# A change to a kernel

A Trainium2 kernel in raw Bass. Each change is traced through the code before it is run; then its result is given, and at the end why.

## The inputs

From the reference program:

~~~python
D_MODEL = 1024
BATCH = 1
SEQ = 256
DEPTH = 2
DEC_BATCH = 8
DEC_SEQ = 4
PAST_LEN = 256
PAGE_SIZE = 128
HEAD_DIM = 64
N_HEADS_A = 8
N_KV_A = 2
N_IDX_HEADS = 4
D_IDX = 64
IDX_TOPK_MAX = 256
N_HEADS_B = 8
N_KV_B = 2
MOBA_BLOCK = 256
MOBA_TOPK_MAX = 3
N_GROUPS = 4
EXPERTS_PER_GROUP = 8
N_EXPERTS = N_GROUPS * EXPERTS_PER_GROUP
D_EXPERT = 256
TOPK_IN_GROUP = 2
MOE_ROW_BLOCK = 128
ROPE_THETA = 10000.0
RMS_EPS = 1e-6
Q_BLOCK_DSA = 128
Q_BLOCK_MOBA = 32
WIDTH_A = N_HEADS_A * HEAD_DIM
KV_WIDTH_A = N_KV_A * HEAD_DIM
WIDTH_B = N_HEADS_B * HEAD_DIM
KV_WIDTH_B = N_KV_B * HEAD_DIM
IN_SPLITS = (WIDTH_A, KV_WIDTH_A, KV_WIDTH_A, N_IDX_HEADS * D_IDX, D_IDX, N_IDX_HEADS,
             WIDTH_B, KV_WIDTH_B, KV_WIDTH_B, D_MODEL, D_MODEL)
D_IN = sum(IN_SPLITS)
kernel_name = 'dsa_moba_hier_moe_decoder_step'
~~~

The reference program's inputs, by name, type and shape:

~~~text
x_prompt: float32 [1, 256, 1024]
x_sample: float32 [8, 4, 1024]
c_prompt: float32 [1, 1024]
c_sample: float32 [8, 1024]
cache_k_a: float32 [2, 20, 128, 2, 64]
cache_v_a: float32 [2, 20, 128, 2, 64]
cache_idx_k: float32 [2, 20, 128, 64]
cache_k_b: float32 [2, 20, 128, 2, 64]
cache_v_b: float32 [2, 20, 128, 2, 64]
page_table: int32 [8, 2]
w_ada: float32 [2, 1024, 6144]
b_ada: float32 [2, 6144]
g_mix: float32 [2, 1024]
w_in: float32 [2, 1024, 3908]
w_proj_a: float32 [2, 512, 1024]
w_proj_b: float32 [2, 512, 1024]
w_out: float32 [2, 1024, 1024]
g_ffn: float32 [2, 1024]
w_router_group: float32 [2, 1024, 4]
b_router_group: float32 [2, 4]
w_router_expert: float32 [2, 1024, 32]
b_router_expert: float32 [2, 32]
w_exp_gate: float32 [2, 32, 1024, 256]
w_exp_up: float32 [2, 32, 1024, 256]
w_exp_down: float32 [2, 32, 256, 1024]
g_final: float32 [1024]
~~~

## The kernel

This version passes the check below. Parts that the changes do not touch are left out, as marked.

~~~python
from contextlib import ExitStack
import concourse.bass as bass
import numpy as np
from concourse import mybir
F32 = mybir.dt.float32
I32 = mybir.dt.int32
ALU = mybir.AluOpType
ACT = mybir.ActivationFunctionType
AX = mybir.AxisListType.X
D = 1024
DEPTH = 2
NP, NB, TS = 256, 8, 4
NS = NB * TS
T = NP + NS
# ... lines 15 to 19 left out
N_EXP, D_EXP, N_GRP = 32, 256, 4
KEEP_P, KEEP_S = 64, 65
EPS = 1e-6
SCALE = HD ** -0.5
OFF = -1.0e30
KD = D // 128
NCOND = 1 + NB
NMOD = 6 * KD
SH1, SC1, GT1, SH2, SC2, GT2 = (i * KD for i in range(6))
# ... lines 29 to 32 left out
P_MOD0 = 0
# ... lines 34 to 36 left out
TB = T // 3
SLOTS = 2 * T
BLK = 32
MAXBLK = T // BLK
SLOTP = SLOTS + BLK
SB = [(i * 128, min(128, SLOTS - i * 128)) for i in range((SLOTS + 127) // 128)]
C_ID, C_ROT, C_ONE, C_LOW, C_SUM, C_ROW = (i * 128 for i in range(6))
# ... lines 44 to 50 left out
C_END = C_REV + T
S_WR = 0
S_GM = S_WR + KD * 36
S_GF = S_GM + KD
S_BA = S_GF + KD
S_BR = S_BA + NMOD
S_END = S_BR + 36
CHUNKS = ["qi0", "qi1", "ki", "ka", "kb"] + [f"qa{i}" for i in range(4)] + [f"qb{i}" for i in range(4)]
UNITS = [("b", 0, 0), ("b", 0, 1), ("b", 1, 0), ("b", 1, 1), ("b", 2, 0),
         ("a", 0, 0), ("a", 0, 1), ("a", 1, 0), ("a", 1, 1), ("a", 2, 0)]
# ... lines 61 to 68 stand in the diff
    late = CHUNKS[5:]
    for i, c in enumerate(late):
        jobs += [f"p.{c}"] + ([f"r.{late[i - 1]}"] if i else [])
    jobs += ["r.qb3"]
    for i in range(len(UNITS) + 1):
# ... lines 74 to 82 left out
        if i:
            jobs += [f"o{i - 1}"]
# ... lines 85 to 99 stand in the diff
NBANK = 4
def stream():
# ... lines 102 to 108 left out
STREAM = stream()
AT = {entry: i for i, entry in enumerate(STREAM)}
# ... lines 111 to 117 stand in the diff
    def __init__(self, full, drained, psum):
        self.full, self.drained, self.psum = full, drained, psum
        self.place = {job: (i % NBANK, i // NBANK) for i, job in enumerate(PLAN)}
    def ap(self, l, name):
        return self.psum[self.place[l, name][0]][:, :]
# ... lines 123 to 125 left out
    def wait_full(self, eng, l, name):
        b, i = self.place[l, name]
        eng.wait_ge(self.full[b], i + 1)
    def wait_drained(self, eng, l, name):
        b, i = self.place[l, name]
        eng.wait_ge(self.drained[b], i + 2)
    def filled(self, ins, l, name):
        ins.then_inc(self.full[self.place[l, name][0]], 1)
    def done(self, ins, l, name):
        ins.then_inc(self.drained[self.place[l, name][0]], 1)
class Signal:
    def __init__(self, sem, per, ahead=0):
        self.sem, self.ahead, self.n, self.l = sem, ahead, 0, 0
        self.per = per if isinstance(per, tuple) else (per,) * DEPTH
    def begin(self, l):
        assert l == 0 or self.n == self.per[l - 1], (self.sem.name, self.n)
        self.l, self.n = l, 0
    def up(self, ins):
        self.n += 1
        assert self.n <= self.per[self.l], (self.sem.name, self.n)
        ins.then_inc(self.sem, 1)
    def wait(self, eng, l, n=None):
        n = self.per[l] if n is None else n
        eng.wait_ge(self.sem, sum(self.per[:l]) + n + self.ahead)
    def wait_so_far(self, eng, l):
        assert l == self.l
        self.wait(eng, l, self.n)
def begin(l, *signals):
    for signal in signals:
        signal.begin(l)
def bc(ap, shape):
    return ap.to_broadcast(shape)
def decoder_trunk(nc, wstream, small, consts, pages, page_table, x_in, c_in, gfin,
                  y_out, ka_out, kb_out, ki_out, vp_out, vs_out):
    with ExitStack() as ctx:
        def sb(name, shape, dt=F32):
            return ctx.enter_context(nc.sbuf_tensor(name, shape, dt))
        def sem(name):
            return ctx.enter_context(nc.semaphore(name))
# ... lines 165 to 167 left out
        mod = sb("mod", [128, NMOD, NCOND])
        gsc = sb("gsc", [128, 2, KD, NCOND])
        sc = sb("sc", [128, KD, 32])
        sm = sb("sm", [128, DEPTH, S_END])
        cs = sb("cs", [128, C_END])
        gf = sb("gf", [128, KD])
        rms = sb("rms", [128, T])
# ... lines 175 to 186 left out
        dest = sb("dest", [128, 12, 3])
        cnt = sb("cnt", [128, 4, N_EXP])
# ... lines 189 to 194 stand in the diff
            n = int(np.prod(shape))
            a = work[:, at:at + n]
# ... lines 197 to 202 left out
        q.update(ki=ki[:, :], ka=ka[:, :], kb=kb[:, :])
# ... lines 204 to 207 left out
        probsT = carve(17984, 2, 512)
        probsN = carve(19008, 256)
# ... lines 210 to 216 stand in the diff
        xsort = carve(0, KD, SLOTP)
        squared = carve(0, KD, T)
# ... lines 219 to 223 left out
        hrow = carve(10240, 3, D)
# ... lines 225 to 229 left out
        sel = carve(13312, 3, SLOTS)
        iota = carve(18208, SLOTS)
        rt = [carve(7552 + i * 128, 128) for i in range(10)]
        P = [ctx.enter_context(nc.psum_tensor(f"ps{i}", [128, 512], F32)) for i in range(8)]
        pgu, pgut, py, pzs = P[4:]
        banks = Banks([sem(f"full{b}") for b in range(NBANK)], [sem(f"drained{b}") for b in range(NBANK)], P[:NBANK])
        w_in = [sem(f"w_in{s}") for s in range(RING)]
        w_free = sem("w_free")
# ... lines 238 to 242 left out
        pages2_in = sem("pages2_in")
        rows_out = sem("rows_out")
# ... lines 245 to 250 stand in the diff
        summed, silu_done, hdn_ready = sem("summed"), sem("silu_done"), sem("hdn_ready")
        y_done, y_kept = sem("y_done"), sem("y_kept")
# ... lines 253 to 256 left out
        mods = Signal(sem("mods"), (3, 1))
        sq = Signal(sem("sq"), 2 * KD, KD)
        ss = Signal(sem("ss"), 2, 1)
        mean = Signal(sem("mean"), 2)
# ... lines 261 to 269 stand in the diff
        ix = Signal(sem("ix"), IX)
        soft = Signal(sem("soft"), sum(SOFT))
        exps = Signal(sem("exps"), sum(EXPS))
        merged = Signal(sem("merged"), 8)
        xmix = Signal(sem("xmix"), 8)
        route = Signal(sem("route"), ROUTE)
        rexp = Signal(sem("rexp"), 2)
        iotas = Signal(sem("iotas"), 2)
        xmoe = Signal(sem("xmoe"), 1)
        sqs = Signal(sem("sqs"), 1)
        xtmp = Signal(sem("xtmp"), 10)
        zp = Signal(sem("zp"), 8)
        xtmp4 = Signal(sem("xtmp4"), 3)
# ... lines 283 to 285 left out
        ident = cs[:, C_ID:C_ID + 128]
        ones = cs[:, C_ONE:C_ONE + 128]
        cos, sin = cs[:, C_COS:C_COS + T], cs[:, C_SIN:C_SIN + T]
        cbias = [cs[:, C_CB0:C_CB0 + 128], cs[:, C_CB1:C_CB1 + 256], cs[:, C_SM:C_SM + T]]
        def hold(eng, count):
            eng.reg_alu(count, count, 0, ALU.max)
        def diag(t, rows0, rows, at=0, width=16):
# ... lines 293 to 296 left out
        def by_seq(ap, n):
            return ap.rearrange("p k (b t) -> p k b t", t=TS)
        @block.sync
        def _(sp):
            sp.dma_start(sc[:, :, :], c_in).then_inc(cond_in, 16)
            sp.dma_start(x[:, :, :], x_in).then_inc(start_in, 16)
            sp.dma_start(cs[:, :], consts).then_inc(start_in, 16)
            for i, (l, pair) in enumerate(STREAM):
                if i >= RING:
                    sp.wait_ge(w_free, i - RING + 1)
                sp.dma_start(ring[:, i % RING, :], wstream[l * PAIRS + pair]).then_inc(w_in[i % RING], 16)
        @block.gpsimd
        def _(g):
# ... lines 310 to 316 left out
            for i in range(1, 4):
                part = within_slots[i * BLK:(i + 1) * BLK, :]
                nc.gpsimd.tensor_scalar(part, part, -1.0 * i * BLK, None, ALU.add).then_inc(slots_made, 1)
                g.wait_ge(slots_made, i + 1)
            g.sem_inc(cosed.sem, 1)
            g.wait_ge(zeroed, 4)
            def step(signal, ins):
                signal.up(ins)
                signal.wait_so_far(g, l)
            seen = g.alloc_register("pool_blocks")
            g.reg_mov(seen, 0)
            for l in range(DEPTH):
                g.dma_start(sm[:, l, :], small[l]).then_inc(small_in, 16)
# ... lines 330 to 336 stand in the diff
                            page = g.value_load(ptab[0:1, b * PAGES + p:b * PAGES + p + 1], min_val=0, max_val=POOL - 1)
                            src = pages[bass.ds(page + l * POOL, 1), :, w0 * 128:(w0 + n) * 128]
                            g.dma_start(pg[:, b, 0:n, p * PAGE:(p + 1) * PAGE],
                                        src.rearrange("o p (n k) -> p (o n) k", n=n)).then_inc(s, 16)
                if l == 0:
                    g.wait_ge(w_free, KD - 1)
                else:
                    xmoe.wait(g, l - 1)
                load_pages(0, 3, pages1_in)
                for i, c in enumerate(CHUNKS):
                    banks.wait_drained(g, l, f"p.{c}")
                    if i >= 2:
                        roped.wait(g, l, i - 1)
                    else:
                        roped.wait(g, l, 0)
                    step(cosed, nc.gpsimd.tensor_tensor(ropecos[i % 2], q[c], cos, ALU.mult))
                    if c == "kb":
                        for n in range(NIDX):
                            k, p0 = n // 2, (n % 2) * HD
                            roped.wait(g, l, 2)
# ... lines 357 to 359 left out
                for br in "ba":
                    roped.wait(g, l)
# ... lines 362 to 371 left out
                for m in range(1, KD - 1):
                    sq.wait(g, l, m + 1)
                    step(sq_added, nc.gpsimd.tensor_tensor(sq_sum, sqt[0] if m == 1 else sq_sum, sqt[m % 2], ALU.add))
                xmix.wait(g, l)
# ... lines 376 to 381 stand in the diff
                        banks.wait_drained(g, l, f"x{k}.{hf}")
                hold(g, seen)
                with g.Fori(0, N_EXP) as e:
                    first = g.value_load(table[0:1, 0, bass.ds(e, 1)], min_val=0, max_val=SLOTS)
                    nblk = g.value_load(table[0:1, 1, bass.ds(e, 1)], min_val=1, max_val=MAXBLK)
                    with g.Fori(0, nblk) as b:
# ... lines 388 to 390 left out
                        nc.gpsimd.tensor_copy(xs[:, :, :], xsort[:, :, bass.ds(at, BLK)]).then_inc(x_staged, 1)
# ... lines 392 to 394 left out
        def _(pe):
            mm = nc.tensor.matmul
# ... lines 397 to 401 left out
            seen = pe.alloc_register("pe_blocks")
# ... lines 403 to 407 left out
            for k in range(KD):
                pe.wait_ge(sq.sem, k + 1)
                last = add_square(k)
            last.then_inc(ss.sem, 1)
            pe.wait_ge(silu_c, 1)
# ... lines 413 to 419 stand in the diff
                    return ring[:, i % RING, :]
                def job(name):
                    assert PLAN[len(issued)] == (l, name), (PLAN[len(issued)], name)
                    issued.append(name)
                    banks.wait_free(pe, l, name)
                    return banks.ap(l, name)
# ... lines 426 to 431 left out
                def free_after(name):
                    used_up.append(name)
                def free_used():
                    while used_up:
                        banks.wait_full(pe, l, used_up.pop(0))
                        pe.sem_inc(w_free, 1)
                def filled(ins, name):
                    banks.filled(ins, l, name)
                    free_used()
                def squares(m, n0):
                    if m:
                        sq.wait(pe, l, n0 + m)
# ... lines 444 to 446 left out
                def modulation(r, of, name):
                    ps = job(name)
                    for k in range(KD):
                        w = weights((P_MOD0, P_MOD1, P_MOD2)[r] + k, of)
                        for c in range(4):
                            last = mm(ps[32 * c:32 * c + 32, :], sc[:, k, :], w[:, c * 512:(c + 1) * 512],
                                      start=(k == 0), stop=(k == KD - 1), skip_group_check=True)
# ... lines 454 to 464 stand in the diff
                if l == 0:
                    modulation(0, 0, "mod0")
                    turn_modulation("mod0", "mt0")
                def project(c, w, t):
                    ps = job(f"p.{c}")
                    for k in range(KD):
                        if c == "qi0" and l:
                            normed.wait(pe, l, k + 1)
                        elif c == "qi0" and k % 2:
                            norm1.wait(pe, l, 4 + (k + 1) // 2)
                        elif c == "qi0":
                            normed.wait(pe, l, k // 2 + 1)
# ... lines 477 to 594 left out
                def turn_jobs(u):
# ... lines 596 to 606 left out
                    else:
                        s = s[:, 0:2 * T].rearrange("p (g k) -> p g k", g=2)
                        ps = job(f"t{u}.0")
                        soft.wait(pe, l, soft_end(u))
# ... lines 611 to 642 left out
                for i in range(len(UNITS) + 1):
# ... lines 644 to 650 left out
                        turn_jobs(i - 1)
# ... lines 652 to 658 stand in the diff
                        if m == 0 and half == 0:
                            banks.wait_drained(pe, l, f"o{len(UNITS) - 1}")
                        last = dense(ps[:, 0:T], w, lambda k: yT[:, 4 * half + k, :], k0=4 * half, n=4)
# ... lines 662 to 667 stand in the diff
                    if m == 0:
                        merged.wait(pe, l)
# ... lines 670 to 731 stand in the diff
                        route.wait(pe, l)
                    filled(mm(ps[:, 0:T], cs[0:4, C_ONE:C_ONE + 128], rows4[0:4, i, :], start=True, stop=True), f"bc{i}")
                zbanks = [banks.psum[b] for b in range(NBANK)] + [pzs]
                for i in range(4):
                    banks.wait_drained(pe, l, f"bc{i}")
# ... lines 737 to 778 left out
                with pe.Fori(0, N_EXP * 3 // RING) as er:
                    for j in range(RING // 3):
# ... lines 781 to 793 left out
                        pe.wait_ge(y_done, pe.snap(seen, min_val=1, max_val=200) + l)
                        pe.sem_inc(w_free, 3)
# ... lines 796 to 799 left out
                pe.sem_inc(w_free, 1)
# ... lines 801 to 805 left out
                for m in range(KD):
                    sq.wait(pe, l, KD + m + 1)
                    mm(pgu[:, 0:NP], ones, squared[:, m, 0:NP], start=(m == 0), stop=(m == KD - 1))
                sqs.wait(pe, l)
# ... lines 810 to 814 left out
        def _(a):
# ... lines 816 to 820 left out
            act(sc[:, :, :], sc[:, :, :], ACT.Silu).then_inc(silu_c, 1)
            a.wait_ge(start_in, 16 * 2)
            for k in range(KD):
                act(h[:, k, :], x[:, k, :], ACT.Square).then_inc(sq.sem, 1)
            seen = a.alloc_register("act_blocks")
            a.reg_mov(seen, 0)
            for l in range(DEPTH):
# ... lines 828 to 836 stand in the diff
                            banks.wait_full(a, l, name)
# ... lines 838 to 845 stand in the diff
                    for k in range(0, KD, 2):
                        normed.up(act(h[:, k, 0:NP], h[:, k, 0:NP], ACT.Identity, scale=gsc[:, 0, k, 0:1], bias=mod[:, SH1 + k, 0:1]))
                else:
                    for k in range(KD):
                        norm1.wait(a, l, 4 + k + 1)
                        normed.up(act(h[:, k, 0:NP], h[:, k, 0:NP], ACT.Identity, bias=mod[:, SH1 + k, 0:1]))
                def raw(c):
# ... lines 853 to 875 left out
                for i in range(len(UNITS) + 1):
# ... lines 877 to 886 left out
                    if i < len(UNITS):
                        soft.wait(a, l, soft_end(i) - SOFT[i] + 2)
# ... lines 889 to 904 left out
                    if i == 6:
                        roped.wait(a, l)
                        banks.wait_drained(a, l, "v0")
                        banks.wait_drained(a, l, "v1")
                        banks.wait_drained(a, l, "v2")
# ... lines 910 to 938 stand in the diff
                with a.Fori(0, N_EXP) as e:
                    nblk = a.value_load(table[0:1, 1, bass.ds(e, 1)], min_val=1, max_val=MAXBLK)
                    with a.Fori(0, nblk) as b:
                        n = a.snap(seen, min_val=0, max_val=200)
                        a.wait_ge(gu_done, n + 2)
                        act(gu, pgu[:, :], ACT.Copy).then_inc(gu_kept, 1)
# ... lines 945 to 949 left out
                act(gu[:, 0:256], pzs[:, 0:256], ACT.Copy).then_inc(zs_kept, 1)
                for k in range(KD):
                    zp.wait(a, l, k + 1)
                    sq.up(act(squared[:, k, 0:NP], x[:, k, 0:NP], ACT.Square))
                xmoe.wait(a, l)
# ... lines 955 to 957 left out
            act(rms[:, :], rms[:, :], ACT.Sqrt).then_inc(final_rt, 1)
# ... lines 959 to 962 left out
            a.wait_ge(rows_out, DEPTH * 16 * 5)
        @block.vector
        def _(d):
            V = nc.vector
            d.sem_inc(roped.sem, 1)
            d.sem_inc(y_kept, 1)
# ... lines 969 to 987 stand in the diff
                    shape = [128, 4, 4, NCOND]
# ... lines 989 to 995 left out
                def gain(which, of, g0, s0):
# ... lines 997 to 1003 stand in the diff
                    add_bias(0, 0, "mt0")
                    gain(0, 0, S_GM, SC1)
                    norm1.wait_so_far(d, l)
# ... lines 1007 to 1009 left out
                norm1.wait_so_far(d, l)
# ... lines 1011 to 1017 left out
                def rope(c):
                    banks.wait_full(d, l, f"r.{c}")
                    ps = banks.ap(l, f"r.{c}")[:, 0:T]
                    roped.wait_so_far(d, l)
# ... lines 1022 to 1024 left out
                    cosed.wait(d, l, i + 1)
                    roped.up(V.tensor_tensor(q[c], ropecos[i % 2], rot, ALU.add))
                def step(ins):
                    ix.up(ins)
                    ix.wait_so_far(d, l)
# ... lines 1030 to 1077 left out
                for u, (br, tb, pair) in enumerate(UNITS):
# ... lines 1079 to 1092 left out
                    if u:
                        soft.wait_so_far(d, l)
                    soft.up(V.tensor_reduce(stat[:, 0, 0:n], s, AX, ALU.max))
                    soft.wait_so_far(d, l)
# ... lines 1097 to 1100 left out
                    exps.wait(d, l, sum(EXPS[:u + 1]))
                    soft.up(V.reciprocal(stat[:, 3, 0:n], stat[:, 2, 0:n]))
                    soft.wait_so_far(d, l)
                    for j in range(n):
                        soft.up(V.tensor_scalar(s[:, j, :], s[:, j, :], stat[:, 3, j:j + 1], None, ALU.mult))
                    if u == len(UNITS) - 2:
# ... lines 1107 to 1112 stand in the diff
                        banks.wait_full(d, l, f"y{c}{m}")
                        gm = gate[:, 8 * half + m, :]
# ... lines 1115 to 1118 left out
                def add_gated(name, m, gt, signal):
# ... lines 1120 to 1127 left out
                    xtmp.wait_so_far(d, l)
                    signal.up(V.tensor_tensor(x[:, m, NP:T], x[:, m, NP:T], rms[:, 0:NS], ALU.add))
                tmp4 = rms[:, 0:NS].rearrange("p (b t) -> p b t", t=TS)
# ... lines 1131 to 1146 stand in the diff
                def trio(i):
                    return dest[0:TB, i, :]
                def spread(ap, n):
                    return bc(ap.unsqueeze(2), [TB, 3, n])
                def first_best(vals, best, out, n, tmp):
# ... lines 1152 to 1155 left out
                    r(V.tensor_reduce(trio(4), out, AX, ALU.max))
                    r(V.tensor_tensor(out, out, spread(trio(4), n), ALU.is_equal))
# ... lines 1158 to 1167 stand in the diff
                for tb in range(3):
                    route.up(V.tensor_tensor(le4[:, tb], lg[:, tb, 4:36].rearrange("p (g e) -> p g e", g=N_GRP),
                                             bc(g4[:, tb, :].unsqueeze(2), [TB, N_GRP, 8]), ALU.add))
                route.wait_so_far(d, l)
                first_best(le, trio(1), hot1, N_EXP, d32)
                r(V.scalar_tensor_tensor(tmp32, hot1, 3.0 * OFF, le, ALU.mult, ALU.add))
                first_best(tmp32, trio(2), hot2, N_EXP, d32)
                r(V.tensor_tensor(hot, hot1, hot2, ALU.add))
# ... lines 1176 to 1186 stand in the diff
                for i, oh in ((9, hot1), (10, hot2)):
# ... lines 1188 to 1200 stand in the diff
                    r(V.scalar_tensor_tensor(cnt[0:1, 2, :], cnt[0:1, 0, :], n * BLK + 0.5, cnt[0:1, 2, :], ALU.is_ge, ALU.add))
                r(V.tensor_copy(table[:, 1, 0:N_EXP], cnt[0:1, 2, :]))
                r(V.tensor_copy(table[:, 1, N_EXP:N_EXP + 1], cs[0:1, C_ONE:C_ONE + 1]))
                rexp.wait(d, l, 1)
                r(V.tensor_reduce(trio(3), e4, AX, ALU.add))
                rexp.wait(d, l)
# ... lines 1207 to 1217 left out
                banks.wait_full(d, l, "rows")
                for i in range(4):
                    ins = V.tensor_scalar(rows4[0:4, i, :], banks.ap(l, "rows")[0:4, 0:T], ident[0:4, i:i + 1], None, ALU.mult)
# ... lines 1221 to 1223 left out
                banks.wait_drained(d, l, "rows")
                xtmp4.wait_so_far(d, l)
# ... lines 1226 to 1230 left out
                for i in range(4):
                    banks.wait_drained(d, l, f"bc{i}")
                hold(d, seen)
                with d.Fori(0, N_EXP) as e:
                    nblk = d.value_load(table[0:1, 1, bass.ds(e, 1)], min_val=1, max_val=MAXBLK)
                    with d.Fori(0, nblk) as b:
                        n = d.snap(seen, min_val=0, max_val=200)
                        d.wait_ge(gut_done, n + 1)
                        V.tensor_reduce(gusum, pgut[:, :].rearrange("p (i c s) -> p i s c", i=4, c=4), AX, ALU.add).then_inc(summed, 1)
                        at = d.snap(e * MAXBLK + b, min_val=0, max_val=N_EXP * MAXBLK - 1)
                        d.wait_ge(comb_ready, n + 1)
                        for i in range(2):
                            V.scalar_tensor_tensor(hit[i], drow[:, 2 + i, :], slot[:, bass.ds(at, 1)], drow[:, i, :],
                                                   ALU.is_equal, ALU.mult).then_inc(hits, 1)
# ... lines 1245 to 1307 left out
def kernel(x_prompt, x_sample, c_prompt, c_sample, cache_k_a, cache_v_a, cache_idx_k, cache_k_b, cache_v_b,
# ... lines 1309 to 1327 left out
    for l in range(DEPTH):
# ... lines 1329 to 1341 left out
        for m in range(8):
            part = slice(m * 128, (m + 1) * 128)
# ... lines 1344 to 1354 left out
    sm = np.zeros((DEPTH, 128, S_END), np.float32)
# ... lines 1356 to 1382 left out
    def rows(a):
# ... lines 1384 to 1394 left out
~~~

## The check

Each version is built for the chip and then run in the instruction-level simulator with its race detector on. The run must end, and the outputs must be finite and agree with the reference within bounds. A version can fail by a data race, a semaphore race, a deadlock, NaN or inf, wrong values, a read of memory that it has not written, or a refusal by the build. The simulator fills memory that was never written with NaN and refuses most reads of bytes that still belong to an earlier tile.

## Change 1, to the kernel above

~~~diff
--- before.py
+++ after.py
@@ -61,8 +61,11 @@
 def turned(u):
     return 1 if UNITS[u][1] == 0 else 2
 BETWEEN = [[f"g{n}"] for n in range(16)] + [["mod1"], ["mt1"], ["mod2"], [], ["mt2"], []]
-ROWS_AT = 2
-NEXT_AT = 5
+GATHERS = [(k, hf) for hf in range(2) for k in range(KD)]
+TURNS = (0, 2, 4, 1, 3, 5)
+ROWS_AT = 4
+NEXT_AT = 10
+NEXT_EARLY = 6
 def plan(l):
     jobs = (["mod0", "mt0"] if l == 0 else []) + ["p.qi0", "p.qi1", "r.qi0", "p.ki", "r.qi1", "wi", "r.ki", "p.ka", "p.kb", "r.ka",
             "wrow", "L0.0", "L0.1", "L1.0", "L1.1", "Ls", "r.kb", "v0", "v1", "v2", "score"]
@@ -85,15 +88,13 @@
     for m in range(KD):
         jobs += [f"ya{m}", f"yb{m}"]
     jobs += [f"out{m}" for m in range(KD)]
-    if l + 1 < DEPTH:
-        jobs += ["next"]
-    jobs += ["router", "h0", "logits"] + [f"h{n}" for n in range(1, 6)] + ["rank"]
-    for k in range(KD):
-        if k == ROWS_AT:
+    jobs += ["rank"] + [f"h{n}" for n in TURNS]
+    for i, (k, hf) in enumerate(GATHERS):
+        if i == ROWS_AT:
             jobs += ["rows"]
-        if k == NEXT_AT and l + 1 < DEPTH:
+        if i == NEXT_AT and l + 1 < DEPTH:
             jobs += ["next_t"]
-        jobs += [f"x{k}.{h}" for h in range(2)]
+        jobs += [f"x{k}.{hf}"]
     jobs += [f"bc{i}" for i in range(4)]
     return jobs
 PLAN = [(l, name) for l in range(DEPTH) for name in plan(l)]
@@ -111,7 +112,7 @@
 SOFT = [5 if u[1] == 2 else 7 for u in UNITS]
 EXPS = [2 if u[1] == 2 else 4 for u in UNITS]
 IX = 68
-R_HOT, R_GAP, R_SEL, R_WTS, ROUTE = 21, 22, 35, 50, 54
+R_HOT, R_GAP, R_SEL0, R_SEL, R_WTS, ROUTE = 23, 24, 37, 43, 58, 62
 def soft_end(u):
     return sum(SOFT[:u + 1])
 class Banks:
@@ -189,6 +190,7 @@
         mraw = sb("mraw", [128, 512])
         yb = sb("yb", [128, 256])
         within_slots = sb("within_slots", [128, MAXBLK])
+        seqs = sb("seqs", [NCOND, NS])
         zero = sb("zero", [1, 128], mybir.dt.bfloat16)
         work = sb("work", [128, 19392])
         def carve(at, *shape):
@@ -210,7 +212,8 @@
         bias_a = [carve(19264, 128), carve(0, 256), carve(256, T)]
         idx = [carve(7488, 128), carve(7616, 256), carve(7872, T)]
         picked = carve(8160, T)
-        lgT = rms[0:36, :]
+        lgb = mraw[0:TB, 0:108]
+        shw = mraw[0:NCOND, 128:164]
         sqt = [carve(16768 + i * T, T) for i in range(2)]
         sq_sum = carve(16768 + 2 * T, T)
         ropecos = [carve(8448 + i * T, T) for i in range(2)]
@@ -245,6 +248,7 @@
         y_stored = sem("y_stored")
         zeroed = sem("zeroed")
         slots_made = sem("slots_made")
+        seqs_made = sem("seqs_made")
         silu_c = sem("silu_c")
         x_staged = sem("x_staged")
         gu_done, gu_kept, gut_done = sem("gu_done"), sem("gu_kept"), sem("gut_done")
@@ -261,9 +265,19 @@
         root = Signal(sem("root"), 2)
         sq_added = Signal(sem("sq_added"), KD - 2)
         norm1 = Signal(sem("norm1"), (4 + KD // 2, 4 + KD))
-        norm2 = Signal(sem("norm2"), 3 + KD)
+        norm2 = Signal(sem("norm2"), 1)
+        shift = Signal(sem("shift"), 2)
+        shift_kept = Signal(sem("shift_kept"), 1)
+        shifted = Signal(sem("shifted"), 2)
+        logits = Signal(sem("logits"), 1)
+        spread_rms = Signal(sem("spread_rms"), 1)
+        rms_kept = Signal(sem("rms_kept"), 1)
+        scaled = Signal(sem("scaled"), 2 + KD)
+        counted = Signal(sem("counted"), 1)
+        next_done = Signal(sem("next_done"), (1, 0))
+        next_kept = Signal(sem("next_kept"), (1, 0))
         normed = Signal(sem("normed"), (KD // 2 + KD, KD + KD))
-        xgain = Signal(sem("xgain"), KD)
+        xgain = Signal(sem("xgain"), 2 * KD)
         cosed = Signal(sem("cosed"), len(CHUNKS), 1)
         roped = Signal(sem("roped"), len(CHUNKS), 1)
         padded = Signal(sem("padded"), 12)
@@ -330,7 +344,7 @@
             g.wait_ge(start_in, 16 * 2)
             g.wait_ge(extra_in, 16 * 2)
             for l in range(DEPTH):
-                begin(l, sq_added, cosed, padded, iotas)
+                begin(l, sq_added, cosed, padded, iotas, scaled)
                 def load_pages(w0, n, s):
                     for b in range(NB):
                         for p in range(PAGES):
@@ -376,6 +390,13 @@
                 step(iotas, nc.gpsimd.iota(iota, [[1, SLOTS]], base=0, channel_multiplier=0,
                                         allow_small_or_imprecise_dtypes=True))
                 step(iotas, nc.gpsimd.memset(xsort[:, :, SLOTS:SLOTP], 0.0))
+                logits.wait(g, l)
+                rms_kept.wait(g, l)
+                step(scaled, nc.gpsimd.tensor_tensor(h[:, :, NP:T], h[:, :, NP:T], bc(rms[:, NP:T].unsqueeze(1), [128, KD, NS]), ALU.mult))
+                hs = by_seq(h[:, :, NP:T], KD)
+                step(scaled, nc.gpsimd.tensor_tensor(hs, hs, bc(mod[:, SH2:SH2 + KD, 1:NCOND].unsqueeze(3), [128, KD, NB, TS]), ALU.add))
+                for k in range(KD):
+                    scaled.up(nc.gpsimd.tensor_tensor(h[:, k, 0:NP], h[:, k, 0:NP], rms[:, 0:NP], ALU.mult))
                 route.wait(g, l)
                 for k in range(KD):
                     for hf in range(2):
@@ -413,7 +434,7 @@
             pe.wait_ge(zeroed, 4)
             issued = []
             for l in range(DEPTH):
-                begin(l, ss)
+                begin(l, ss, shift, logits, spread_rms, counted, next_done)
                 def weights(pair, of=l):
                     i = AT[of, pair]
                     pe.wait_ge(w_in[i % RING], 16 * (i // RING + 1))
@@ -454,11 +475,23 @@
                         if k < KD - 1:
                             last.then_inc(w_free, 1)
                     filled(last, name)
-                    if name != "next":
-                        free_after(name)
+                    free_after(name)
+                def next_modulation(part):
+                    for k in part:
+                        w = weights(P_MOD0 + k, l + 1)
+                        for c in range(4):
+                            last = mm(pzs[32 * c:32 * c + 32, :], sc[:, k, :], w[:, c * 512:(c + 1) * 512],
+                                      start=(k == 0), stop=(k == KD - 1), skip_group_check=True)
+                        if k < KD - 1:
+                            last.then_inc(w_free, 1)
+                        else:
+                            next_done.up(last)
                 def turn_modulation(raw, name):
                     ps = job(name)
-                    banks.wait_drained(pe, l, raw)
+                    if raw == "next":
+                        next_kept.wait(pe, l)
+                    else:
+                        banks.wait_drained(pe, l, raw)
                     for j in range(4):
                         last = nc.tensor.transpose(ps[:, j * 128:(j + 1) * 128], mraw[:, j * 128:(j + 1) * 128], ident)
                     filled(last, name)
@@ -652,7 +685,18 @@
                     between(BETWEEN[2 * i + 1])
                     if i:
                         value_job(i - 1)
+                banks.wait_drained(pe, l, "mt1")
+                for k in range(KD):
+                    last = mm(py[0:NCOND, 112:148], mod[:, SH2 + k, :], sm[:, l, S_WR + k * 36:S_WR + (k + 1) * 36],
+                              start=(k == 0), stop=(k == KD - 1))
+                shift.up(last)
                 for m in range(KD):
+                    if m == 1:
+                        shift_kept.wait(pe, l)
+                        mm(py[0:TB, 160:196], bc(ident[0:NCOND, 0:1], [NCOND, TB]), shw, start=True, stop=True)
+                        mm(py[0:TB - NS, 196:232], bc(ident[0:NCOND, 0:1], [NCOND, TB - NS]), shw, start=True, stop=True)
+                        pe.wait_ge(seqs_made, 1)
+                        shift.up(mm(py[TB - NS:TB, 196:232], seqs[:, :], shw, start=True, stop=True))
                     w = weights(P_PROJ + m // 2)[:, (m % 2) * 1024:(m % 2) * 1024 + 1024]
                     for half, c in enumerate("ab"):
                         ps = job(f"y{c}{m}")
@@ -662,6 +706,14 @@
                         filled(last, f"y{c}{m}")
                     if m % 2:
                         free_after(f"yb{m}")
+                def route_logits(k):
+                    xgain.wait(pe, l, 2 * (k + 1))
+                    for tb in range(3):
+                        last = mm(py[0:TB, tb * 36:(tb + 1) * 36], h[:, k, tb * TB:(tb + 1) * TB],
+                                  sm[:, l, S_WR + k * 36:S_WR + (k + 1) * 36], start=(k == 0), stop=(k == KD - 1),
+                                  skip_group_check=True)
+                    if k == KD - 1:
+                        logits.up(last)
                 for m in range(KD):
                     w = weights(P_OUT + m // 2)[:, (m % 2) * 1024:(m % 2) * 1024 + 1024]
                     ps = job(f"out{m}")
@@ -670,62 +722,69 @@
                     filled(dense(ps[:, 0:T], w, lambda k: gate[:, k, :]), f"out{m}")
                     if m % 2 and (m < KD - 1 or l + 1 < DEPTH):
                         free_after(f"out{m}")
+                    if m:
+                        route_logits(m - 1)
                 sq_added.wait(pe, l)
-                mm(pgu[:, 0:T], ones, sq_sum, start=True, stop=False)
+                for tb in range(3):
+                    mm(py[0:TB, 108 + tb:109 + tb], sq_sum[:, tb * TB:(tb + 1) * TB], ones[:, 0:1], start=True, stop=False,
+                       skip_group_check=True)
                 sq.wait(pe, l, KD)
-                ss.up(mm(pgu[:, 0:T], ones, sqt[1], start=False, stop=True))
+                for tb in range(3):
+                    last = mm(py[0:TB, 108 + tb:109 + tb], sqt[1][:, tb * TB:(tb + 1) * TB], ones[:, 0:1], start=False, stop=True,
+                              skip_group_check=True)
+                ss.up(last)
+                route_logits(KD - 1)
                 if l + 1 < DEPTH:
                     free_used()
-                    modulation(0, l + 1, "next")
                 assert not used_up, used_up
-                ps = job("router")
-                for k in range(KD):
-                    normed.wait(pe, l, normed.per[l] - KD + k + 1)
-                    last = mm(ps[0:36, 0:T], sm[:, l, S_WR + k * 36:S_WR + (k + 1) * 36], h[:, k, :], start=(k == 0), stop=(k == KD - 1))
-                filled(last, "router")
+                norm2.wait(pe, l)
+                for tb in range(3):
+                    last = mm(pgu[:, tb * TB:(tb + 1) * TB], bc(dest[0:TB, 11, tb:tb + 1], [TB, 128]), ident[0:TB, 0:TB],
+                              start=True, stop=True)
+                spread_rms.up(last)
+                if l + 1 < DEPTH:
+                    next_modulation(range(NEXT_EARLY))
                 def turn_h(n):
                     ps = job(f"h{n}")
                     tb, k0 = n // 2, 4 * (n % 2)
                     for i in range(4):
                         last = nc.tensor.transpose(ps[0:TB, i * 128:(i + 1) * 128], h[:, k0 + i, tb * TB:(tb + 1) * TB], ident)
                     filled(last, f"h{n}")
-                turn_h(0)
-                ps = job("logits")
-                banks.wait_drained(pe, l, "router")
-                hold(pe, seen)
-                for tb in range(3):
-                    last = nc.tensor.transpose(ps[0:TB, tb * 36:(tb + 1) * 36], lgT[:, tb * TB:(tb + 1) * TB], ident[0:36, 0:36])
-                filled(last, "logits")
-                for n in range(1, 6):
-                    turn_h(n)
                 ps = job("rank")
                 route.wait(pe, l, R_HOT)
                 hot = rt[9][:, 0:96].rearrange("p (t e) -> p t e", t=3)
                 for tb in range(3):
+                    last = mm(ps[:, 96:128], cs[0:TB, C_ONE:C_ONE + 128], hot[0:TB, tb, :], start=(tb == 0), stop=(tb == 2))
+                counted.up(last)
+                for tb in range(3):
                     for t2 in range(tb + 1):
                         wt = C_LOW if t2 == tb else C_ONE
-                        mm(ps[0:TB, tb * 32:(tb + 1) * 32], cs[0:TB, wt:wt + TB], hot[0:TB, t2, :], start=(t2 == 0), stop=(t2 == tb))
-                for tb in range(3):
-                    last = mm(ps[:, 96:128], cs[0:TB, C_ONE:C_ONE + 128], hot[0:TB, tb, :], start=(tb == 0), stop=(tb == 2))
+                        last = mm(ps[0:TB, tb * 32:(tb + 1) * 32], cs[0:TB, wt:wt + TB], hot[0:TB, t2, :],
+                                  start=(t2 == 0), stop=(t2 == tb))
                 filled(last, "rank")
-                for k in range(KD):
-                    for hf in range(2):
-                        if k == ROWS_AT and hf == 0:
-                            ps = job("rows")
-                            route.wait(pe, l, R_WTS)
-                            for tb in range(3):
-                                last = nc.tensor.transpose(ps[0:4, tb * TB:(tb + 1) * TB], dest[0:TB, 7:11, tb], ident[0:TB, 0:TB])
-                            filled(last, "rows")
-                        if k == NEXT_AT and hf == 0 and l + 1 < DEPTH:
-                            turn_modulation("next", "next_t")
-                        ps = job(f"x{k}.{hf}")
-                        if k == 0 and hf == 0:
-                            route.wait(pe, l, R_SEL)
-                            banks.wait_drained(pe, l, "h5")
+                for i, n in enumerate(TURNS):
+                    if i % 3 == 0:
+                        normed.wait(pe, l, normed.per[l] - KD + 4 * (i // 3 + 1))
+                    turn_h(n)
+                if l + 1 < DEPTH:
+                    next_modulation(range(NEXT_EARLY, KD))
+                for i, (k, hf) in enumerate(GATHERS):
+                    if i == ROWS_AT:
+                        ps = job("rows")
+                        route.wait(pe, l, R_WTS)
                         for tb in range(3):
-                            last = mm(ps[:, 0:T], hrow[0:TB, tb, k * 128:(k + 1) * 128], sel[0:TB, tb, hf * T:(hf + 1) * T],
-                                      start=(tb == 0), stop=(tb == 2))
-                        filled(last, f"x{k}.{hf}")
+                            last = nc.tensor.transpose(ps[0:4, tb * TB:(tb + 1) * TB], dest[0:TB, 7:11, tb], ident[0:TB, 0:TB])
+                        filled(last, "rows")
+                    if i == NEXT_AT and l + 1 < DEPTH:
+                        turn_modulation("next", "next_t")
+                    ps = job(f"x{k}.{hf}")
+                    if k == 0:
+                        route.wait(pe, l, (R_SEL0, R_SEL)[hf])
+                        banks.wait_drained(pe, l, "h5")
+                    for tb in range(3):
+                        last = mm(ps[:, 0:T], hrow[0:TB, tb, k * 128:(k + 1) * 128], sel[0:TB, tb, hf * T:(hf + 1) * T],
+                                  start=(tb == 0), stop=(tb == 2))
+                    filled(last, f"x{k}.{hf}")
                 for i in range(4):
                     ps = job(f"bc{i}")
                     if i == 0:
@@ -828,9 +887,9 @@
                 def copy_out(name, out, src):
                     banks.wait_full(a, l, name)
                     banks.done(act(out, src, ACT.Copy), l, name)
-                def square_root(which):
+                def square_root(which, ap):
                     mean.wait(a, l, which + 1)
-                    root.up(act(rms[:, :], rms[:, :], ACT.Sqrt))
+                    root.up(act(ap, ap, ACT.Sqrt))
                 def between(names):
                     for name in names:
                         if name[0] == "g":
@@ -838,8 +897,8 @@
                             banks.done(act(gate[:, int(name[1:]), :], banks.ap(l, name)[:, 0:T], ACT.Sigmoid), l, name)
                         elif name[:3] == "mod":
                             copy_out(name, mraw[:, :], banks.ap(l, name))
-                begin(l, root, exps, rexp, sq, normed, sqs)
-                square_root(0)
+                begin(l, root, exps, rexp, sq, normed, sqs, shift_kept, rms_kept, next_kept)
+                square_root(0, rms[:, :])
                 if l == 0:
                     between(["mod0"])
                     norm1.wait(a, l, 4)
@@ -910,29 +969,31 @@
                         for out, src in ((ka_out[l], ka[:, :]), (kb_out[l], kb[:, :]), (ki_out[l], ki[0:HD, :]),
                                          (vp_out[l].rearrange("n p c -> p n c"), v[:, 0:2, :]), (vs_out[l], v[0:NS, 2, :])):
                             a.dma_start(out, src).then_inc(rows_out, 16)
+                shift.wait(a, l, 1)
+                shift_kept.up(act(shw, py[0:NCOND, 112:148], ACT.Copy))
                 for k in range(KD):
                     xmix.wait(a, l, k + 1)
                     if k > 1:
                         sq_added.wait(a, l, max(1, k - 2))
                     sq.up(act(sqt[k % 2], x[:, k, :], ACT.Square))
-                square_root(1)
+                square_root(1, dest[0:TB, 11, :])
+                spread_rms.wait(a, l)
+                rms_kept.up(act(rms[:, :], pgu[:, 0:T], ACT.Copy))
                 for k in range(KD):
-                    norm2.wait(a, l, 3 + k + 1)
+                    scaled.wait(a, l, 2 + k + 1)
                     normed.up(act(h[:, k, 0:NP], h[:, k, 0:NP], ACT.Identity, bias=mod[:, SH2 + k, 0:1]))
-                if l + 1 < DEPTH:
-                    copy_out("next", mraw[:, :], banks.ap(l, "next"))
-                copy_out("router", lgT, banks.ap(l, "router")[0:36, 0:T])
-                copy_out("h0", hrow[0:TB, 0, 0:512], banks.ap(l, "h0")[0:TB, :])
-                route.wait(a, l, 3)
+                for n in TURNS:
+                    copy_out(f"h{n}", hrow[0:TB, n // 2, (n % 2) * 512:(n % 2 + 1) * 512], banks.ap(l, f"h{n}")[0:TB, :])
+                route.wait(a, l, 5)
                 ex = rt[2][0:TB, 0:12]
                 rexp.up(act(ex, rt[1][0:TB, 0:12], ACT.Exp))
-                for n in range(1, 6):
-                    copy_out(f"h{n}", hrow[0:TB, n // 2, (n % 2) * 512:(n % 2 + 1) * 512], banks.ap(l, f"h{n}")[0:TB, :])
                 route.wait(a, l, R_GAP)
                 rexp.up(act(dest[0:TB, 6, :], dest[0:TB, 5, :], ACT.Exp))
-                for k in range(KD):
-                    for hf in range(2):
-                        copy_out(f"x{k}.{hf}", xsort[:, k, hf * T:(hf + 1) * T], banks.ap(l, f"x{k}.{hf}")[:, 0:T])
+                if l + 1 < DEPTH:
+                    next_done.wait(a, l)
+                    next_kept.up(act(mraw[:, :], pzs[:, :], ACT.Copy))
+                for k, hf in GATHERS:
+                    copy_out(f"x{k}.{hf}", xsort[:, k, hf * T:(hf + 1) * T], banks.ap(l, f"x{k}.{hf}")[:, 0:T])
                 for i in range(4):
                     copy_out(f"bc{i}", drow[:, i, :], banks.ap(l, f"bc{i}")[:, 0:T])
                 hold(a, seen)
@@ -969,19 +1030,20 @@
             d.sem_inc(comb_ready, 1)
             d.wait_ge(start_in, 16 * 2)
             d.wait_ge(extra_in, 16 * 2)
+            V.tensor_copy(seqs[:, :].rearrange("p (b t) -> p b t", t=TS),
+                          bc(ident[0:NCOND, 1:NCOND].unsqueeze(2), [NCOND, NB, TS])).then_inc(seqs_made, 1)
             seen = d.alloc_register("dve_blocks")
             d.reg_mov(seen, 0)
             for l in range(DEPTH):
-                begin(l, mods, mean, norm2, roped, ix, soft, merged, xgain, xmix, route, xmoe, xtmp, xtmp4, zp)
+                begin(l, mods, mean, norm2, roped, ix, soft, merged, xgain, xmix, route, xmoe, xtmp, xtmp4, zp, shifted)
                 if l == 0:
                     begin(l, norm1)
-                def scales(which):
-                    norm = (norm1, norm2)[which]
-                    ss.wait(d, l, which)
+                def scales():
+                    ss.wait(d, l, 0)
                     mean.up(V.tensor_scalar(rms[:, :], pgu[:, 0:T], 1.0 / D, EPS, ALU.mult, ALU.add))
-                    root.wait(d, l, which + 1)
-                    norm.up(V.reciprocal(rms[:, :], rms[:, :]))
-                    norm.wait_so_far(d, l)
+                    root.wait(d, l, 1)
+                    norm1.up(V.reciprocal(rms[:, :], rms[:, :]))
+                    norm1.wait_so_far(d, l)
                 hs = by_seq(h[:, :, NP:T], KD)
                 hs_shape = [128, KD, NB, TS]
                 def add_bias(r, of, name):
@@ -997,7 +1059,7 @@
                     mods.up(V.scalar_tensor_tensor(gsc[:, which, :, :], mod[:, s0:s0 + KD, :], 1.0,
                                                    bc(sm[:, of, g0:g0 + KD].unsqueeze(2), [128, KD, NCOND]), ALU.add, ALU.mult))
                     mods.wait_so_far(d, l)
-                scales(0)
+                scales()
                 if l == 0:
                     norm1.up(V.tensor_tensor(h[:, :, :], x[:, :, :], bc(rms[:, :].unsqueeze(1), [128, KD, T]), ALU.mult))
                     d.wait_ge(small_in, DEPTH * 16)
@@ -1107,6 +1169,11 @@
                         add_bias(1, l, "mt1")
                 add_bias(2, l, "mt2")
                 gain(1, l, S_GF, SC2)
+                shift.wait(d, l)
+                lgb3 = lgb.rearrange("p (t c) -> p t c", t=3)
+                router_bias = bc(sm[0:TB, l, S_BR:S_BR + 36].unsqueeze(1), [TB, 3, 36])
+                shifted.up(V.tensor_tensor(lgb3[:, 0:2, :], bc(py[0:TB, 160:196].unsqueeze(1), [TB, 2, 36]), router_bias[:, 0:2, :], ALU.add))
+                shifted.up(V.tensor_tensor(lgb3[:, 2, :], py[0:TB, 196:232], router_bias[:, 2, :], ALU.add))
                 for m in range(KD):
                     for half, c in enumerate("ab"):
                         banks.wait_drained(d, l, f"g{8 * half + m}")
@@ -1131,16 +1198,10 @@
                 for m in range(KD):
                     add_gated(f"out{m}", m, GT1, xmix)
                     xmix.wait_so_far(d, l)
+                    xgain.up(V.tensor_scalar(h[:, m, 0:NP], x[:, m, 0:NP], gsc[:, 1, m, 0:1], None, ALU.mult))
                     xgain.up(V.tensor_tensor(h[:, m, NP:T].rearrange("p (b t) -> p b t", t=TS),
                                              x[:, m, NP:T].rearrange("p (b t) -> p b t", t=TS),
                                              bc(gsc[:, 1, m, 1:NCOND].unsqueeze(2), [128, NB, TS]), ALU.mult))
-                scales(1)
-                xgain.wait(d, l)
-                norm2.up(V.tensor_tensor(h[:, :, NP:T], h[:, :, NP:T], bc(rms[:, NP:T].unsqueeze(1), [128, KD, NS]), ALU.mult))
-                norm2.wait_so_far(d, l)
-                norm2.up(V.tensor_tensor(hs, hs, bc(mod[:, SH2:SH2 + KD, 1:NCOND].unsqueeze(3), hs_shape), ALU.add))
-                for k in range(KD):
-                    norm2.up(V.scalar_tensor_tensor(h[:, k, 0:NP], x[:, k, 0:NP], gsc[:, 1, k, 0:1], rms[:, 0:NP], ALU.mult, ALU.mult))
                 def r(ins):
                     route.up(ins)
                     route.wait_so_far(d, l)
@@ -1158,10 +1219,15 @@
                 lg = rt[0][0:TB, 0:108].rearrange("p (t c) -> p t c", t=3)
                 d4, e4, g4 = (rt[i][0:TB, 0:12].rearrange("p (t c) -> p t c", t=3) for i in (1, 2, 3))
                 le, d32, hot1, hot2, tmp32, hot = (rt[i][0:TB, 0:96].rearrange("p (t c) -> p t c", t=3) for i in (4, 5, 6, 7, 8, 9))
-                banks.wait_full(d, l, "logits")
-                banks.done(V.tensor_tensor(lg, banks.ap(l, "logits")[0:TB, 0:108].rearrange("p (t c) -> p t c", t=3),
-                                           bc(sm[0:TB, l, S_BR:S_BR + 36].unsqueeze(1), [TB, 3, 36]), ALU.add), l, "logits")
-                banks.wait_drained(d, l, "logits")
+                ss.wait(d, l, 1)
+                mean.up(V.tensor_scalar(trio(11), py[0:TB, 108:111], 1.0 / D, EPS, ALU.mult, ALU.add))
+                root.wait(d, l, 2)
+                norm2.up(V.reciprocal(trio(11), trio(11)))
+                norm2.wait_so_far(d, l)
+                logits.wait(d, l)
+                r(V.tensor_tensor(lg, py[0:TB, 0:108].rearrange("p (t c) -> p t c", t=3), spread(trio(11), 36), ALU.mult))
+                shifted.wait(d, l)
+                r(V.tensor_tensor(lg, lg, lgb3, ALU.add))
                 first_best(lg[:, :, 0:4], trio(0), g4, 4, d4)
                 r(V.tensor_scalar(g4, g4, -1.0, -OFF, ALU.add, ALU.mult))
                 le4 = rt[4][0:TB, 0:96].rearrange("p (t g e) -> p t g e", t=3, g=N_GRP)
@@ -1176,11 +1242,12 @@
                 assert route.n == R_HOT, route.n
                 r(V.tensor_tensor(trio(5), trio(2), trio(1), ALU.subtract))
                 assert route.n == R_GAP, route.n
-                banks.wait_full(d, l, "rank")
+                counted.wait(d, l)
                 ps = banks.ap(l, "rank")
                 r(V.tensor_copy(cnt[:, 0, :], ps[:, 96:128]))
                 r(V.tensor_tensor_scan(cnt[:, 1, :], cs[:, C_ONE:C_ONE + N_EXP], cnt[:, 0, :], 0.0, ALU.mult, ALU.add))
                 r(V.tensor_tensor(cnt[:, 1, :], cnt[:, 1, :], cnt[:, 0, :], ALU.subtract))
+                banks.wait_full(d, l, "rank")
                 banks.done(V.tensor_tensor(d32, ps[0:TB, 0:96].rearrange("p (t c) -> p t c", t=3),
                                            bc(cnt[0:TB, 1, :].unsqueeze(1), [TB, 3, N_EXP]), ALU.add), l, "rank")
                 banks.wait_drained(d, l, "rank")
@@ -1188,13 +1255,16 @@
                     r(V.tensor_tensor(tmp32, oh, d32, ALU.mult))
                     r(V.tensor_reduce(trio(i), tmp32, AX, ALU.add))
                 iotas.wait(d, l)
-                for tb in range(3):
-                    route.up(V.tensor_scalar(sel[0:TB, tb, :], iota[0:TB, :], dest[0:TB, 9, tb:tb + 1], None, ALU.is_equal))
+                for hf, seen_sel in enumerate((R_SEL0, R_SEL)):
+                    part = slice(hf * T, (hf + 1) * T)
+                    for tb in range(3):
+                        route.up(V.tensor_scalar(sel[0:TB, tb, part], iota[0:TB, part], dest[0:TB, 9, tb:tb + 1], None, ALU.is_equal))
+                    route.wait_so_far(d, l)
+                    for tb in range(3):
+                        route.up(V.scalar_tensor_tensor(sel[0:TB, tb, part], iota[0:TB, part], dest[0:TB, 10, tb:tb + 1],
+                                                        sel[0:TB, tb, part], ALU.is_equal, ALU.add))
+                    assert route.n == seen_sel, route.n
                 route.wait_so_far(d, l)
-                for tb in range(3):
-                    route.up(V.scalar_tensor_tensor(sel[0:TB, tb, :], iota[0:TB, :], dest[0:TB, 10, tb:tb + 1], sel[0:TB, tb, :],
-                                                    ALU.is_equal, ALU.add))
-                assert route.n == R_SEL, route.n
                 r(V.tensor_copy(table[:, 0, 0:N_EXP], cnt[0:1, 1, :]))
                 r(V.tensor_scalar(cnt[0:1, 2, :], cnt[0:1, 0, :], BLK + 0.5, 1.0, ALU.is_ge, ALU.add))
                 for n in range(2, MAXBLK):
~~~

### Trace

1. Hunks in order.
- Constants: `GATHERS`, `TURNS`, `ROWS_AT = 4`, `NEXT_AT = 10`, `NEXT_EARLY = 6`.
- `plan`: drops `next`, `router`, `logits`; puts `rank` before the six `h` jobs; gathers go half by half.
- `R_*` counts move; `R_SEL0` is new.
- `seqs` [9, 32], `lgb` and `shw` inside `mraw`, `seqs_made`, and new Signals.
- Pool: scales `h` by `rms`, adds sample shifts, raises `scaled`.
- PE: next modulation goes to `pzs`; shift products, router logits and sums of squares go to `py`; `rms` is spread through `pgu`; `rank` is split by `counted`.
- ACT: copies `shw`, roots `dest` row 11, copies `rms`, adds bias, copies `mraw`.
- DVE: makes `seqs` and `lgb`, writes prompt `h` early, forms logits as product times rms plus shift, and builds `sel` in halves.

2. Job order. `PLAN` after `out7` is rank, h0, h2, h4, h1, h3, h5, then gathers with `rows` before index 4 and `next_t` before index 10. PE calls `job("rank")`, then `turn_h(n)` over `TURNS`, then the same loop over `GATHERS`. They match, so the assert in `job` holds.

3. Route counts. Two `r` calls (multiply, add `lgb3`) replace a `banks.done` that counted nothing: 21 becomes 23 and 22 becomes 24. The old distance 22 to 35 held 6 sel steps. The new 24 to 37 has the same 7 others plus 6 for half 0, and half 1 gives 43. 15 more give 58, and 4 more give 62. ACT's `route.wait(a, l, 5)` is the old 3 plus 2. Counts agree.

4. Other counts. `xgain` rises twice per m, 16 in all. `scaled` is 2 + 8. `shift` rises at the first product and at the seqs product, 2. `norm2` rises once. `normed` in layer 0 is 4 + 8, so `normed.per[l] - KD + 4` is 8 and then 12. `next_done` is (1, 0), raised only at k = 7 of layer 0. All agree.

5. Is `shw` or `lgb` overwritten or read early? PE issues `shift.up` after the `mt2` transposes of `mraw`, and ACT waits `shift` 1 before writing `shw`. PE waits `shift_kept` at m = 1 before reading it. DVE writes `lgb` after `shift` 2. ACT's later write of all `mraw` stands behind `route.wait(a, l, R_GAP)`, after DVE's read of `lgb`. Shapes: [9, 96] by [9, 36] gives [96, 36]; [9, 32] by [9, 36] lands at `py[64:96]`, a legal start. Sound.

6. Could Pool alter `h` while PE forms logits? `logits.wait(g, l)` comes before the first scaling, and `logits.up` sits on the last product of k = 7. ACT adds bias to slice k after `scaled` 3 + k. PE transposes slices 0 to 3 after `normed` 4 of the group, and slices 4 to 7 after 8. Pool touches no PSUM, since `rms` comes through ACT's copy of `pgu`. Ordered.

7. A cycle? DVE's ranking needs `norm2`, whose root needs only `mean` 2, then `logits`. Pool waits `logits` and `rms_kept`. PE waits `norm2`, then `R_HOT`, then `normed`. ACT copies the h banks before `rexp`, and those need only Pool. DVE's `iotas` comes before Pool's new waits. No loop among printed lines.

8. Do the written bits survive the router sums in `py`? Three groups are interleaved:
`for tb in range(3): last = mm(py[0:TB, tb * 36:(tb + 1) * 36], ..., start=(k == 0), ... skip_group_check=True)`.
TB is 96, so each output spans quadrants 0 to 2 of one bank. The Trainium skill's PSUM page says that a first-flag matmul clears the bits of the whole 2 KiB bank over the quadrants it writes, leaving data, and a later unflagged matmul overwrites where the bit is clear.
- k = 0, tb = 0: bits set on columns 0 to 35.
- k = 0, tb = 1: all cleared, 36 to 71 set.
- k = 0, tb = 2: all cleared, 72 to 107 set.
- k = 1, tb = 0 and 1: bits clear, so k = 1 replaces k = 0. tb = 2 adds.
- k = 4: all bits set, all add.
The k = 0 slice is lost for 192 of 288 tokens. `skip_group_check` only removes the group check's objection. The `modulation` use differs: its four outputs lie in four different quadrants.

9. The squares come next in the same bank: `mm(py[0:TB, 108 + tb:109 + tb], sq_sum..., start=True, stop=False`. PE order is `route_logits(6)`, these three, the three with `sqt[1]`, then `route_logits(KD - 1)`. Each start clears columns 0 to 107 too. Bits left after tb = 2: column 110 only. The second pass then overwrites columns 108 and 109 with the square of slice 7 alone and adds into 110. At k = 7 the logits columns have clear bits, so all three blocks hold only slice 7's product. Thus `trio(11)` gives an inverse rms from one slice of eight for two thirds of the tokens, and every routing logit misses seven slices. `spread_rms` carries that scale to `h`, and the outputs change with no NaN, as `EPS` and positive squares keep the root finite.

10. Are the completed shift groups harmed? Their bytes at 160 to 231 are complete, and clearing bits leaves data. DVE's `shifted` reads come before its `xgain` steps, on which `route_logits(0)` waits. That part is fine.

11. Is DVE's read of `py[0:TB, 108:111]` apart from PE's writes? DVE waits `ss`, raised on the last squares product. PE then issues `route_logits(KD - 1)` into the same bank and quadrants, held only by `xgain` 16, which DVE raised before its `ss` wait. Nothing orders these accesses. The bytes are disjoint, yet the PSUM page calls it a bank collision. The `rank` bank repeats it: DVE copies columns 96 to 127 after `counted` while PE writes columns 0 to 95. Whether they meet in time depends on the schedule.

12. `pzs` for the next modulation: layer 0 has no earlier printed user, and `turn_modulation` waits `next_kept`. `pgu` was last read by `scales`, long before. Both close.

13. Weighing: the lost partial sums of steps 8 and 9 occur on every schedule and change both routing and normalisation. The unordered bank sharing of step 11 is a real second fault and would surface earlier if the detector works by bank, but its bytes do not overlap and its collision depends on timing. The forecast is finite outputs that differ from the reference.

Verdict before the run: it gives wrong values (chance of passing: 27 in 100).

### Result

The version failed with a data race.

~~~text
PsumBankConflict: PSUM bank conflict (core 0): DVE READ(ps6) and the earlier PE WRITE(ps6) both use PSUM bank 6, partitions 0-31, and nothing orders them: the earlier instruction is PE instruction #852 and engine DVE is only synchronized with PE instructions through #849.
Prior Instruction I-3261 :  PE Matmult out=[dt.float32@ps6_set+72:[[512, 96], [1, 36]]] in=[dt.float32@sm_set+252:[[776, 128], [1, 36]], dt.float32@h_set+2208:[[2304, 128], [1, 96]]] start_tensor_calc=False stop_tensor_calc=True tile_size=(128, 128) tile_position=(0, 0)  update:S[logits]++1
Current Instruction I-7189 : DVE TensorScalarPtr wait:S[ss]>=2 out=[dt.float32@dest_set+33:[[36, 96], [1, 3]]] in=[dt.float32@ps6_set+108:[[512, 96], [1, 3]], 0.0009765625, 0.000001] op0=AluOpType.mult reverse0=False op1=AluOpType.add reverse1=False apply_transpose=False is_tensor_scalar_addr=False is_scalar_tensor_tensor=False is_tensor_tensor_scan=False negate_second_output=False  update:S[mean]++1
~~~

## Trying a fix

Step 11 found it: PE #852 is the `route_logits` product at `ps6` column 72, DVE's read at 108 waits only `ss`, through #849. DVE must wait `logits`; the counts need a bank apart from `rank`. Steps 8 and 9 also hold: one start flag must serve all `py` groups.

~~~diff
--- before.py
+++ after.py
@@ -711,5 +711,5 @@
                     for tb in range(3):
                         last = mm(py[0:TB, tb * 36:(tb + 1) * 36], h[:, k, tb * TB:(tb + 1) * TB],
-                                  sm[:, l, S_WR + k * 36:S_WR + (k + 1) * 36], start=(k == 0), stop=(k == KD - 1),
+                                  sm[:, l, S_WR + k * 36:S_WR + (k + 1) * 36], start=(k == 0 and tb == 0), stop=(k == KD - 1),
                                   skip_group_check=True)
                     if k == KD - 1:
@@ -727,5 +727,5 @@
                 sq_added.wait(pe, l)
                 for tb in range(3):
-                    mm(py[0:TB, 108 + tb:109 + tb], sq_sum[:, tb * TB:(tb + 1) * TB], ones[:, 0:1], start=True, stop=False,
+                    mm(py[0:TB, 108 + tb:109 + tb], sq_sum[:, tb * TB:(tb + 1) * TB], ones[:, 0:1], start=False, stop=False,
                        skip_group_check=True)
                 sq.wait(pe, l, KD)
@@ -755,5 +755,5 @@
                 hot = rt[9][:, 0:96].rearrange("p (t e) -> p t e", t=3)
                 for tb in range(3):
-                    last = mm(ps[:, 96:128], cs[0:TB, C_ONE:C_ONE + 128], hot[0:TB, tb, :], start=(tb == 0), stop=(tb == 2))
+                    last = mm(py[:, 232:264], cs[0:TB, C_ONE:C_ONE + 128], hot[0:TB, tb, :], start=(tb == 0), stop=(tb == 2))
                 counted.up(last)
                 for tb in range(3):
@@ -1221,9 +1221,9 @@
                 le, d32, hot1, hot2, tmp32, hot = (rt[i][0:TB, 0:96].rearrange("p (t c) -> p t c", t=3) for i in (4, 5, 6, 7, 8, 9))
                 ss.wait(d, l, 1)
+                logits.wait(d, l)
                 mean.up(V.tensor_scalar(trio(11), py[0:TB, 108:111], 1.0 / D, EPS, ALU.mult, ALU.add))
                 root.wait(d, l, 2)
                 norm2.up(V.reciprocal(trio(11), trio(11)))
                 norm2.wait_so_far(d, l)
-                logits.wait(d, l)
                 r(V.tensor_tensor(lg, py[0:TB, 0:108].rearrange("p (t c) -> p t c", t=3), spread(trio(11), 36), ALU.mult))
                 shifted.wait(d, l)
@@ -1245,5 +1245,5 @@
                 counted.wait(d, l)
                 ps = banks.ap(l, "rank")
-                r(V.tensor_copy(cnt[:, 0, :], ps[:, 96:128]))
+                r(V.tensor_copy(cnt[:, 0, :], py[:, 232:264]))
                 r(V.tensor_tensor_scan(cnt[:, 1, :], cs[:, C_ONE:C_ONE + N_EXP], cnt[:, 0, :], 0.0, ALU.mult, ALU.add))
                 r(V.tensor_tensor(cnt[:, 1, :], cnt[:, 1, :], cnt[:, 0, :], ALU.subtract))
~~~

After `logits` no PE write to `py` remains until the counts, which wait `R_HOT`, behind DVE's reads. The first router product clears the bits of quadrants 0 to 2; columns 36 to 110 are then overwritten once and added to. `logits` needs only `xgain` 16, so no cycle arises, and no count moves. The risk is a left-out use of `py`, or another fault that the first one hid. Chance of passing: 77 in 100.

The patched version passed the check.

The run confirms the added order and that the outputs agree; the patched version was not run on a chip. The start flags and the move of the counts were not tested alone. It cures the fault but gives up the overlap of DVE's mean and ACT's root with `route_logits(KD - 1)`. "`logits` needs only `xgain` 16" is false: PE first passes `sq_added.wait(pe, l)` and `sq.wait(pe, l, KD)`. DVE's `ss` wait already stood behind both, so the moved wait still closes no cycle. "the counts need a bank apart from `rank`" is too strict: waiting for the full `rank` bank before the copy, as the kernel did before the change, would also order it. "all `py` groups" holds for those open together.

## Why change 1 failed

The Trainium skill's PSUM page decides it: two engines may not touch one bank and 32-partition quadrant at once, whatever the columns.

Before the change the sums of squares had `pgu` to themselves, with `ss` raised on their last product, and DVE read the `logits` and `rank` banks after `wait_full`.

A chip can be harmed: by the same page an overlap in time raises `PSUM_COLLISION` and colliding reads mostly return wrong data. Whether these two meet in time was not run.

The trace in hindsight. Step 13 went wrong. Step 11 had the exact pair and found "Nothing orders these accesses", but step 13 ranked it lower because "its bytes do not overlap and its collision depends on timing". It granted that the fault "would surface earlier if the detector works by bank", then forecast as if the detector needs shared bytes or an actual meeting. The check fails any data race, the PSUM rule goes by bank and quadrant, and a missing order is present on every schedule. The race is also met before outputs could be compared. Step 7 is also wrong that the copies of the h banks "need only Pool": PE issues the transposes after `rank`, which waits `R_HOT` from DVE, and after `normed`, which ACT raises. No cycle follows, since DVE reaches `R_HOT` and drains `rank` before it waits `rexp`.

Steps 8 and 9 recount correctly under the PSUM page's rule: repeated starts in one bank clear the other groups' bits over the quadrants they write. The failing run stopped before showing their effect, so no run has shown the wrong values. The patched version lacks that fault: among the router and squares products in `py`, only the one at k = 0, tb = 0 starts. It also lacks step 11's `rank` hazard, since the counts go to `py[:, 232:264]`.

To carry over. When partial results share a PSUM bank and a semaphore releases another engine to read or write there, check every later write that the producer issues to that bank and quadrant, whatever its columns: it must be ordered before or after that access. An unordered pair ranks as a failure certain on every schedule under this check, ahead of wrong values that only the final comparison would show.
